# A change to a kernel

A Trainium2 kernel in raw Bass. Each change is traced through the code before it is run; then its result is given, and at the end why.

## The inputs

From the reference program:

~~~python
D_MODEL = 1024
BATCH = 1
SEQ = 256
DEPTH = 2
DEC_BATCH = 8
DEC_SEQ = 4
PAST_LEN = 2048
PAGE_SIZE = 128
N_MIXERS = 2
N_CONV_LAYERS = (DEPTH + N_MIXERS - 1) // N_MIXERS
N_RET_LAYERS = DEPTH // N_MIXERS
CONV_DIM = D_MODEL
CONV_WIDTH = 3
RET_HEADS = 4
RET_DK = D_MODEL // RET_HEADS
RET_DV = 2 * RET_DK
RET_CHUNK = 128
ROPE_BASE = 10000.0
N_MEM = 256
XA_HEADS = 4
XA_DIM = D_MODEL // XA_HEADS
XA_WIDTH = XA_HEADS * XA_DIM
N_GROUPS = 4
EXPERTS_PER_GROUP = 8
N_EXPERTS = N_GROUPS * EXPERTS_PER_GROUP
TOP_K_IN_GROUP = 2
EXPERT_FF = 256
EPS = 1e-6
CONV_MIX_W = 3 * CONV_DIM
CONV_IN = CONV_MIX_W + XA_WIDTH
CONV_OUT_IN = CONV_DIM + XA_WIDTH
RET_MIX_W = 2 * RET_HEADS * RET_DK + 2 * RET_HEADS * RET_DV
RET_IN = RET_MIX_W + XA_WIDTH
RET_OUT_IN = RET_HEADS * RET_DV + XA_WIDTH
kernel_name = 'hybrid_conv_retention_hmoe_step'
_drawn_inputs = setup_inputs
def setup_inputs(seed: int = 0) -> dict:
    key = jax.random.key(seed)
    ks = jax.random.split(key, 24)
    f32 = jnp.float32
    def nrm(k, shape, scale):
        return jax.random.normal(k, shape, f32) * scale
    return {
        'x_prompt': nrm(ks[0], (BATCH, SEQ, D_MODEL), 1.0),
        'x_sample': nrm(ks[1], (DEC_BATCH, DEC_SEQ, D_MODEL), 1.0),
        'state_conv': nrm(ks[2], (N_CONV_LAYERS, DEC_BATCH, CONV_WIDTH - 1, CONV_DIM), 1.0),
        'state_ret': nrm(ks[3], (N_RET_LAYERS, DEC_BATCH, RET_HEADS, RET_DK, RET_DV), 0.25),
        'cache_mem_k': nrm(ks[4], (DEPTH, DEC_BATCH, N_MEM, XA_HEADS, XA_DIM), 1.0),
        'cache_mem_v': nrm(ks[5], (DEPTH, DEC_BATCH, N_MEM, XA_HEADS, XA_DIM), 1.0),
        'mem_prompt': nrm(ks[6], (BATCH, N_MEM, D_MODEL), 1.0),
        'norm_mix': 1.0 + nrm(ks[7], (DEPTH, D_MODEL), 0.02),
        'norm_ffn': 1.0 + nrm(ks[8], (DEPTH, D_MODEL), 0.02),
        'mem_norm': 1.0 + nrm(ks[9], (DEPTH, D_MODEL), 0.02),
        'w_mem_kv': nrm(ks[10], (DEPTH, D_MODEL, 2 * XA_WIDTH), D_MODEL ** -0.5),
        'conv_w_in': nrm(ks[11], (N_CONV_LAYERS, D_MODEL, CONV_IN), D_MODEL ** -0.5),
        'conv_w': nrm(ks[12], (N_CONV_LAYERS, CONV_WIDTH, CONV_DIM), CONV_WIDTH ** -0.5),
        'conv_w_out': nrm(ks[13], (N_CONV_LAYERS, CONV_OUT_IN, D_MODEL), CONV_OUT_IN ** -0.5),
        'ret_w_in': nrm(ks[14], (N_RET_LAYERS, D_MODEL, RET_IN), D_MODEL ** -0.5),
        'ret_gn': 1.0 + nrm(ks[15], (N_RET_LAYERS, RET_HEADS * RET_DV), 0.02),
        'ret_w_out': nrm(ks[16], (N_RET_LAYERS, RET_OUT_IN, D_MODEL), RET_OUT_IN ** -0.5),
        'moe_w_group': nrm(ks[17], (DEPTH, D_MODEL, N_GROUPS), D_MODEL ** -0.5),
        'moe_w_router': nrm(ks[18], (DEPTH, D_MODEL, N_EXPERTS), D_MODEL ** -0.5),
        'moe_w_gate_up': nrm(ks[19], (DEPTH, N_EXPERTS, D_MODEL, 2 * EXPERT_FF), D_MODEL ** -0.5),
        'moe_w_down': nrm(ks[20], (DEPTH, N_EXPERTS, EXPERT_FF, D_MODEL), EXPERT_FF ** -0.5),
        'final_norm': 1.0 + nrm(ks[21], (D_MODEL,), 0.02),
    }
def setup_inputs(seed=0):
    import zlib
    import numpy as np
    out = dict(_drawn_inputs(seed))
    spreads = {}
    factors = {'mem_norm': 2.768, 'ret_gn': 3.099, 'final_norm': 2.752}
    for name, (base, spread) in spreads.items():
        noise = np.random.default_rng([zlib.crc32(name.encode()), seed]).standard_normal(out[name].shape)
        drawn = base * np.exp(spread * noise) if base else spread * noise
        out[name] = __import__('jax').numpy.asarray(drawn.astype(out[name].dtype))
    for name, factor in factors.items():
        out[name] = (out[name] * factor).astype(out[name].dtype)
    return out
~~~

## The kernel

This version passes the check below. Parts that the changes do not touch are left out, as marked.

~~~python
from contextlib import ExitStack
import numpy as np
import concourse.bass as bass
from concourse import mybir
F32 = mybir.dt.float32
I32 = mybir.dt.int32
U32 = mybir.dt.uint32
ALU = mybir.AluOpType
ACT = mybir.ActivationFunctionType
AX = mybir.AxisListType
P = 128
D = 1024
KD = D // P
TP, NB, NS = 256, 8, 4
TD = NB * NS
T = TP + TD
# ... lines 17 to 30 left out
PACKS = NE // PK
# ... lines 32 to 49 left out
SEQ_B = ([x for h in range(H) for x in [("rin", 3 * h + c) for c in range(3)] + [("st", 2 * h + f) for f in range(2)]]
         + [("rin", 12), ("rin", 13)]
# ... lines 52 to 57 left out
def constant_columns():
    cols = [("ident", P), ("ones", P), ("tri", P), ("iota", NE), ("cos", T), ("sin", T),
# ... lines 60 to 66 left out
def parameter_columns():
    cols = [("mix0", 8), ("mix1", 8), ("ffn0", 8), ("ffn1", 8), ("mem0", 8), ("mem1", 8), ("final", 8),
# ... lines 69 to 76 left out
def build(nc, a):
    with ExitStack() as ctx:
# ... lines 79 to 81 left out
        def S(name):
            if name not in sems:
                sems[name] = ctx.enter_context(nc.semaphore(name))
            return sems[name]
        ring = sb("ring", R * SLOT)
        cst = sb("cst", NCC)
        par = sb("par", NPC)
        xT_ = sb("xT", KD * T)
        hT_ = sb("hT", KD * T)
        small = sb("small", 96)
        arena = sb("arena", 20992)
        bank = [ctx.enter_context(nc.psum_tensor(f"bank{i}", [P, 512], F32)) for i in range(8)]
        def C(name, rows=P):
            o, w = CC[name]
            return cst[0:rows, o:o + w]
        def G(name):
            o, w = PC[name]
            return par[:, o:o + w]
        def ar(off, n):
            return arena[:, off:off + n]
        def v3(ap, k):
            return ap.rearrange("p (k t) -> p k t", k=k)
        HM1, KTO, VO, SQO, CATO, PHO, QMO = 0, 2048, 4096, 6144, 8448, 15360, 18688
        xT, hT = v3(xT_[:, :], KD), v3(hT_[:, :], KD)
        hm1 = v3(ar(HM1, KD * NM), KD)
        KT = v3(ar(KTO, 2048), 8)
        V = v3(ar(VO, 2048), 2)
        sq = v3(ar(SQO, KD * T), KD)
        cat = v3(ar(CATO, 24 * T), 24)
        memT = v3(ar(CATO, KD * NM), KD)
        hm0 = v3(ar(CATO + 2048, KD * NM), KD)
        qx = v3(ar(PHO, 8 * T), 8)
        qm_ = ar(QMO, 8 * T)
        qm = v3(qm_, 8)
        qm_diag = qm.rearrange("p h (b x) -> p h b x", x=TD + NS)[:, :, :, 0:NS]
        c_sb = [ar(SQO + 288 * i, T) for i in range(2)]
        full = [ar(SQO + 576 + 306 * i, 306) for i in range(2)]
        yc = [ar(SQO + 1188 + 288 * i, T) for i in range(2)]
        stc = v3(ar(PHO + 2304, 128), 8)
        cvp = v3(ar(PHO + 2432, 16), 8)
        cvs = v3(ar(PHO + 2448, 128), 8)
        Pm = [hT_[:, 256 * i:256 * i + 256] for i in range(2)]
        PT = [v3(hT_[:, 512 + 512 * i:1024 + 512 * i], 2) for i in range(2)]
        od = hT_[:, 1536:1792]
        mx, nb_, rs, rr = (small[:, 9 * i:9 * i + 9] for i in range(4))
        qTh, kTh = v3(ar(PHO, 576), 2), v3(ar(PHO + 576, 576), 2)
        vtok = v3(ar(PHO + 2304, 1024), 2)
        s1, on = v3(ar(HM1, 1024), 2), v3(ar(HM1 + 1024, 1024), 2)
# ... lines 130 to 135 stand in the diff
        th = [ar(SQO + 1184 + 288 * i, T) for i in range(2)]
        bn6, mv, gv = small[:, 36:48], small[:, 48:52], small[:, 52:56]
        idle = small[0:1, 62:63]
        nrm = ar(PHO + 2752, 576)
        ms, rstd = nrm[:, 0:288], nrm[:, 288:576]
        ro = [PHO]
        def rt(n, dt=F32):
            x = ar(ro[0], n)
            ro[0] += n
            return x if dt == F32 else x.bitcast(dt)
        rl = v3(rt(108), 3)
        lgp, gm8, em8, e8 = (v3(rt(24), 3) for _ in range(4))
        gi8, ei8 = (v3(rt(24, U32), 3) for _ in range(2))
        g4 = v3(rt(12), 3)
        gf, ng, ne, gs, es, fr = (rt(3) for _ in range(6))
        pen = v3(rt(12), 3)
        lem = rt(96).rearrange("p (b g e) -> p b g e", b=3, g=NG)
        ef, pe2, idxf = (v3(rt(6), 3) for _ in range(3))
        oh = rt(192).rearrange("p (b k e) -> p b k e", b=3, k=2)
        prod = rt(192).rearrange("p (b k e) -> p b k e", b=3, k=2)
        M, Gm = v3(rt(96), 3), v3(rt(96), 3)
        cmx, cgt, npf = rt(1), rt(PASSES - 1), rt(1)
        rk = v3(rt(3 * NE), 3)
        wr_sb = rt(288)
        npass = small[:, 60:62].bitcast(I32)
        ROUTE = 1408
        assert ro[0] <= PHO + ROUTE and PHO + ROUTE + SLOT <= 20992
        htok = [ar(CATO + 1024 * i, 1024) for i in range(3)]
        yo = ar(CATO + 3072, 1024)
        onehot = ar(SQO, 3 * P).rearrange("p (b c s) -> p b c s", b=3, c=PK)
        gated = ar(SQO + 384, 3 * P).rearrange("p (b c s) -> p b c s", b=3, c=PK)
        onehot_m, gated_m = v3(ar(SQO, 3 * P), 3), v3(ar(SQO + 384, 3 * P), 3)
        act_, tg = ar(SQO + 768, FF), ar(SQO + 1024, FF)
        actT = v3(ar(SQO + 1280, FF), 2)
        GT = ar(SQO + (KD - 1) * T, T)
        xgT, xg = v3(ar(CATO + 4096, 1024), KD), ar(CATO + 5120, 1024)
        xgT_x, xg_x = v3(ar(HM1, 1024), KD), ar(HM1 + 1024, 1024)
        def slot(s):
            return ring[:, s * SLOT:(s + 1) * SLOT]
        def landed(eng, name):
            n = AT[name]
            eng.wait_ge(S(f"landed{n % R}"), 16 * (n // R + 1))
            return slot(n % R)
        def beside(name):
# ... lines 180 to 182 left out
            if kind == 3:
                return hT_[:, 0:half], ar(HM1, half)
            return ar(o[kind], half), ar(o[kind] + half, half)
# ... lines 186 to 194 left out
        NORM = {"mem": 0, "mix0": 1, "ffn0": 2, "mix1": 3, "ffn1": 4, "final": 5}
        COLLECTED = {"mix0": 0, "ffn0": 1, "ffn1": 2}
        NORM_DONE = {"mem": 16, "mix0": 24, "ffn0": 32, "mix1": 40, "ffn1": 48, "final": 56}
        def wait_used(eng, name):
# ... lines 199 to 203 left out
            sem, v = {"kv0": ("kv_sum", 2 * (c + 1)), "kv1": ("kv_sum", 8 + 2 * (c + 1)),
                      "cin": ("cin_sum", 4 * (c + 1)), "rin": ("rin_sum", 4 * (c + 1)),
# ... lines 206 to 211 left out
        def _(sp):
# ... lines 213 to 225 left out
            def spill(L):
                sp.wait_ge(S(f"npass{L}"), 1)
                more = sp.value_load(npass[0:1, L:L + 1], min_val=0, max_val=PASSES - 1)
                with sp.If(more > 0):
                    sp.wait_ge(S("y_added"), KD * PACKS * (L + 1))
                    with sp.Fori(0, more) as p:
                        with sp.Fori(0, PACKS) as i:
                            sp.wait_ge(S(f"spill_dve{L}"), p * (STEP_DVE * PACKS) + i * STEP_DVE + SPILL_DVE["began"])
                            for j in range(SPILL):
                                src = a["gu"][bass.ds(i * 4 + (L * 4 * PACKS + j), 1)] if j < 4 else \
                                    a["dn"][bass.ds(i * 2 + (L * 2 * PACKS + j - 4), 1)]
                                sp.dma_start(slot(j), src.rearrange("a p n -> p (a n)")) \
                                  .then_inc(S(f"spill_landed{L}"), 16)
                    sp.wait_ge(S(f"spilled{L}"), 1)
            def load_beside(name):
# ... lines 241 to 247 left out
                if kind in (0, 2):
                    sp.wait_ge(S("conv_stored"), 32)
                    sp.wait_ge(S("normed"), NORM_DONE[f"ffn{l}"])
# ... lines 251 to 253 left out
                src, dst = source(name), beside(name)
                for q in range(2):
                    sp.dma_start(dst[q], src[:, q * (SLOT // 2):(q + 1) * (SLOT // 2)]).then_inc(S(f"beside{kind}"), 16)
            for name in SEQ:
# ... lines 258 to 263 left out
                src = source(name)
                sp.dma_start(slot(n % R)[:, 0:src.shape[1]], src).then_inc(S(f"landed{n % R}"), 16)
                if n == 0:
                    sp.dma_start(xT, a["xT"]).then_inc(S("x_in"), 16)
# ... lines 268 to 270 left out
        def _(pe):
            def norm_sum(name, n):
                if name in COLLECTED:
                    pe.wait_ge(S("squares_added"), COLLECTED[name] + 1)
                for k in (0, KD - 1) if name in COLLECTED else range(KD):
                    pe.wait_ge(S("squared"), KD * NORM[name] + k + 1)
                    mm = pe.matmul(bank[7][:, 0:n], C("ones"), sq[:, k, 0:n], start=(k == 0), stop=(k == KD - 1))
                mm.then_inc(S("sumsq"), 1)
            KV_BANKS = ((0, 1, 2, 3, 4, 5, 6, 7), (4, 7, 0, 1, 4, 7, 4, 7))
            def memory_kv(i, j):
                c, mb = divmod(j, 2)
                src = (hm0, hm1)[i]
                w = v3(landed(pe, (f"kv{i}", c)), KD)
                if c < 2:
                    for o in range(2):
                        f = (2 * mb + o) * P
                        for k in range(KD):
                            if i == 0 and j == 0 and o == 0:
                                pe.wait_ge(S("normed"), k + 1)
                            mm = pe.matmul(bank[KV_BANKS[i][j]][:, o * NM:(o + 1) * NM], w[:, k, f:f + P],
                                           src[:, k, :], start=(k == 0), stop=(k == KD - 1), skip_group_check=True)
                    mm.then_inc(S("kv_sum"), 1)
                    return
                for k in range(KD):
                    mm = pe.matmul(bank[KV_BANKS[i][j]][:, :], src[:, k, mb * P:(mb + 1) * P], w[:, k, :],
                                   start=(k == 0), stop=(k == KD - 1))
                mm.then_inc(S("kv_sum"), 1)
            def attention(i):
# ... lines 299 to 319 left out
                def turn(j):
# ... lines 321 to 325 left out
                    for mb in range(2):
                        mm = pe.transpose(bank[3 + j % 2][:, mb * P:(mb + 1) * P], Pm[j % 2][:, mb * P:(mb + 1) * P],
                                          C("ident"))
# ... lines 329 to 363 left out
                for dt in range(2):
                    mm = pe.transpose(bank[0][:, dt * P:(dt + 1) * P], od[:, dt * P:(dt + 1) * P], C("ident"))
                mm.then_inc(S("od_turned"), 1)
            def project_out(i, kt):
# ... lines 368 to 378 left out
                norm_sum(f"ffn{i}", T)
            def route(i):
                pe.wait_ge(S("router_in"), 16 * (i + 1))
                wr = v3(wr_sb, KD)
                for b, (t0, n) in enumerate(BLK):
                    for k in range(KD):
                        if b == 0:
                            pe.wait_ge(S("normed"), NORM_DONE[f"ffn{i}"] - KD + k + 1)
                        mm = pe.matmul(bank[6][0:n, b * 36:b * 36 + 36], hT[:, k, t0:t0 + n], wr[:, k, :],
                                       start=(k == 0), stop=(k == KD - 1))
                mm.then_inc(S("logits"), 1)
                for j in range(6):
# ... lines 391 to 394 left out
                    for k in range(4):
                        mm = pe.transpose(bank[j % 4][0:n, k * P:(k + 1) * P], hT[:, 4 * half + k, t0:t0 + n],
                                          C("ident"))
# ... lines 398 to 401 left out
                for b in range(3):
                    for bb in range(b + 1):
                        mm = pe.matmul(bank[5][:, b * NE:(b + 1) * NE], C("tri") if bb == b else C("ones"),
                                       M[:, bb, :], start=(bb == 0), stop=(bb == b))
                for bb in range(3):
                    mm = pe.matmul(bank[5][:, 3 * NE:4 * NE], C("ones"), M[:, bb, :], start=(bb == 0), stop=(bb == 2))
# ... lines 408 to 445 left out
            def turn_gates():
                for b, (t0, n) in enumerate(BLK):
                    mm = pe.transpose(bank[7][:, t0:t0 + n], gated_m[0:n, b, :], C("ident", n)[:, 0:n])
                return mm
            def turn_act():
                for f in range(2):
                    mm = pe.transpose(bank[3][:, f * P:(f + 1) * P], act_[:, f * P:(f + 1) * P], C("ident"))
                return mm
            def turn_picked(n, src):
                for k in range(4):
                    mm = pe.transpose(bank[n][:, k * P:(k + 1) * P], src[:, (4 * n + k) * P:(4 * n + k + 1) * P],
                                      C("ident"))
# ... lines 458 to 460 left out
            def experts(L):
# ... lines 462 to 469 left out
                def combine(i):
# ... lines 471 to 473 left out
                    for o in range(KD):
                        if o == 1:
                            pe.wait_ge(S("actT_out"), PACKS * L + min(i + 2, PACKS))
                        if o >= 3:
                            pe.wait_ge(S("y_added"), KD * PACKS * L + KD * i + o - 2)
# ... lines 479 to 481 left out
                for i in range(PACKS):
# ... lines 483 to 487 left out
                    if i >= 2:
                        pe.wait_ge(S("y_added"), KD * PACKS * L + KD * (i - 1))
# ... lines 490 to 499 left out
                    pe.wait_ge(S("gated"), PACKS * L + i + 1)
                    if i:
                        pe.wait_ge(S("gt_out"), PACKS * L + i)
                    turn_gates().then_inc(S("gt_turned"), 1)
                    pe.wait_ge(S("act_ready"), PACKS * L + i + 1)
                    turn_act().then_inc(S("act_turned"), 1)
                    if i:
                        combine(i - 1)
                    if i + 1 < PACKS:
                        turn_x(i + 1)
                    pe.wait_ge(S("actT_out"), PACKS * L + i + 1)
                    for n in range(2):
                        down_half(n, landed(pe, ("dn", (L, i, n)))).then_inc(S("y_sum"), 1)
                combine(PACKS - 1)
                with pe.If(more > 0):
                    pe.wait_ge(S("y_added"), KD * PACKS * L + KD * PACKS)
                    with pe.Fori(0, more) as p:
                        with pe.Fori(0, PACKS) as i:
                            it = p * PACKS + i
                            pe.wait_ge(S(f"spill_dve{L}"), it * STEP_DVE + SPILL_DVE["selected"])
                            picked(onehot_m, bank).then_inc(S(f"spill_pe{L}"), 1)
                            pe.wait_ge(S(f"spill_dve{L}"), it * STEP_DVE + SPILL_DVE["x_out"])
                            turn_picked(0, xg_x)
                            turn_picked(1, xg_x).then_inc(S(f"spill_pe{L}"), 1)
                            pe.wait_ge(S(f"spill_dve{L}"), it * STEP_DVE + SPILL_DVE["xt_out"])
                            for c in range(4):
                                pe.wait_ge(S(f"spill_landed{L}"), it * (16 * SPILL) + 16 * SPILL)
                                mm = gate_up_chunk(c, halves(slot(c)), xgT_x)
                            mm.then_inc(S(f"spill_pe{L}"), 1)
                            pe.wait_ge(S(f"spill_dve{L}"), it * STEP_DVE + SPILL_DVE["gated"])
                            turn_gates().then_inc(S(f"spill_pe{L}"), 1)
                            pe.wait_ge(S(f"spill_dve{L}"), it * STEP_DVE + SPILL_DVE["act"])
                            turn_act().then_inc(S(f"spill_pe{L}"), 1)
                            pe.wait_ge(S(f"spill_dve{L}"), it * STEP_DVE + SPILL_DVE["actT_out"])
                            for n in range(2):
                                mm = down_half(n, slot(4 + n))
                            mm.then_inc(S(f"spill_pe{L}"), 1)
                            pe.wait_ge(S(f"spill_dve{L}"), it * STEP_DVE + SPILL_DVE["gates_out"])
                            pe.wait_ge(S(f"spill_dve{L}"), it * STEP_DVE + SPILL_DVE["rows_out"])
                            for o in range(KD):
                                if o >= 3:
# ... lines 541 to 557 stand in the diff
            for j in range(4):
                memory_kv(0, j)
            norm_sum("mix0", T)
            for j in range(4, 8):
                if j == 7:
                    pe.wait_ge(S("ms_out"), 2)
                memory_kv(0, j)
            pe.wait_ge(S("kt_out"), 4)
            pe.wait_ge(S("v_out"), 4)
            pe.wait_ge(S("normed"), NORM_DONE["mix0"])
            def conv_drained(c, o):
                if c >= 2 and o == 0:
                    pe.wait_ge(S("conv_out"), c - 1)
                    pe.wait_ge(S("qx_out0"), c - 1)
            for c in range(8):
                project_in("cin", c, hT, conv_drained)
            pe.wait_ge(S("conv_out"), 8)
            pe.wait_ge(S("qx_out0"), 8)
            attention(0)
            project_out(0, 16)
            pe.wait_ge(S("ms_out"), 3)
# ... lines 579 to 586 stand in the diff
                pe.wait_ge(S("kvar_ready"), 2 * h + half + 1)
                pe.wait_ge(S("r_vdec"), h + 1)
                if n == 0 and h + 1 < H:
                    pe.wait_ge(S("roped"), h + 2)
                elif n == 0:
                    pe.wait_ge(S("qx_out1"), 1)
                for j in range(4):
                    if n:
                        pe.wait_ge(S("d_state"), 16 * h + 4 * (n - 1) + j + 1)
                    g = slice(32 * j, 32 * j + 32)
                    pe.matmul(bank[j][:, :], kvar[half][g, dt * P:(dt + 1) * P], vdec[g, :],
                              start=True, stop=True).then_inc(S("d_add"), 1)
            def query_drained(c, o):
                h = c // 3
                if h and o < 2:
                    pe.wait_ge(S("r_gg"), 4 * (h - 1) + 3 + o)
                elif h:
                    pe.wait_ge(S("r_s1out"), 2 * (h - 1) + o - 1)
                if h and o == 2:
                    fold_outputs(h - 1)
            def fold_outputs(h):
                pe.wait_ge(S("d_ocr"), h + 1)
                pe.wait_ge(S("r_std"), h + 1)
                pe.matmul(bank[4][32 * h:32 * h + 32, :], C("fold")[:, 0:TD], ocr, start=True, stop=True,
                          skip_group_check=True).then_inc(S("d_fold"), 1)
            def values(h):
                w = v3(landed(pe, ("rin", 3 * h + 1)), KD)
                if h:
                    pe.wait_ge(S("d_odec"), h)
                for b in range(2):
                    if h and b:
                        pe.wait_ge(S("r_head"), h)
                    for k in range(KD):
                        mm = pe.matmul(bank[4 + b][:, :], hT[:, k, b * P:(b + 1) * P], w[:, k, :],
                                       start=(k == 0), stop=(k == KD - 1))
                        if k == KD - 1:
                            mm.then_inc(S("rin_sum"), 1)
                        if h and (b, k) in QUAD_AFTER:
                            state_quad(h - 1, QUAD_AFTER[(b, k)])
                for k in range(KD):
                    g = slice(32 * (k % 4), 32 * (k % 4) + 32)
                    mm = pe.matmul(bank[6][g, :], hT[:, k, dec_t], w[:, k, :], start=(k < 4), stop=(k >= 4),
                                   skip_group_check=True)
                mm.then_inc(S("rin_sum"), 2)
            def keys_and_scores(h):
# ... lines 632 to 634 left out
                for c in range(2):
                    for dt in range(2):
                        mm = pe.transpose(bank[7][:, (2 * c + dt) * P:(2 * c + dt + 1) * P],
                                          kTh[:, dt, c * P:(c + 1) * P], C("ident"))
# ... lines 639 to 654 left out
                for dt in range(2):
                    for j in range(4):
                        mm = pe.matmul(bank[5][32 * j:32 * j + 32, dt * P:(dt + 1) * P], kTh[:, dt, dec_t],
                                       C("ident"), start=True, stop=True, skip_group_check=True)
                mm.then_inc(S("r_dec"), 1)
                pe.wait_ge(S("r_vpart"), h + 1)
                pe.matmul(bank[6][:, :], C("fold"), ocr, start=True, stop=True).then_inc(S("r_vfold"), 1)
            def gate_drained(c, o):
                h = c // 3
                if o < 2 and h:
                    pe.wait_ge(S("d_state"), 16 * (h - 1) + 13 + o)
                elif o >= 2:
                    pe.wait_ge(S("r_gg"), 4 * h + o - 1)
                if o == 2:
                    retention(h)
            def retention(h):
                pe.wait_ge(S("r_ktail"), 2 * h + 2)
                if h:
                    pe.wait_ge(S("d_state"), 16 * h)
                for dt in range(2):
                    for c in range(2):
                        mm = pe.matmul(bank[2 + dt][:, :], ktail[:, c, dt * P:(dt + 1) * P], vtok[:, c, :],
                                       start=(c == 0), stop=(c == 1))
                    mm.then_inc(S("r_s1"), 1)
                pe.wait_ge(S("r_st"), h + 1)
                pe.wait_ge(S("kvar_ready"), 2 * h + 2)
                pe.matmul(bank[5][:, :], ST[:, 0:P], vtok[:, 0, :], start=True, stop=True).then_inc(S("r_o"), 1)
                pe.wait_ge(S("r_vdec"), h + 1)
                for c in range(2):
                    mm = pe.matmul(bank[6][:, :], ST[:, (1 + c) * P:(2 + c) * P], vtok[:, c, :],
                                   start=(c == 0), stop=(c == 1))
                mm.then_inc(S("r_o"), 1)
            def cross_states(h):
                for f in range(2):
                    st = landed(pe, ("st", 2 * h + f)).rearrange("p (j d n) -> p j d n", j=4, d=2)
                    for dt in range(2):
                        for j in range(4):
                            b = 4 * f + j
                            pe.matmul(bank[7][32 * j:32 * j + 32, :], qm[:, 2 * h + dt, 32 * b:32 * b + 32],
                                      st[:, j, dt, :], start=(f == 0 and dt == 0), stop=(j > 0 and f == 1 and dt == 1),
                                      skip_group_check=True)
                pe.wait_ge(S("r_std"), h + 1)
                g = slice(32 * h, 32 * h + 32)
                pe.matmul(bank[7][0:TD, :], STd[g, :], vdec[g, :], start=False, stop=True,
                          skip_group_check=True).then_inc(S("d_cross"), 1)
            def turn_outputs(h):
                for c in range(2):
                    pe.wait_ge(S("r_normed"), 2 * h + c + 1)
                    for e in range(4):
# ... lines 704 to 710 stand in the diff
                project_in("rin", 3 * h + 2, hT, gate_drained)
                cross_states(h)
                turn_outputs(h)
                project_in("rin", 3 * h + 3, hT, query_drained)
            def last_drained(c, o):
                if o == 0:
                    pe.wait_ge(S("d_odec"), H)
                    state_quad(H - 1, 0)
                elif o == 1:
                    pe.wait_ge(S("r_head"), H)
                    state_quad(H - 1, 1)
                else:
                    if o == 2:
                        pe.wait_ge(S("r_normed"), 9)
                        for e in range(4):
                            mm = pe.transpose(bank[7][:, e * P:(e + 1) * P], on[:, 0, e * P:(e + 1) * P], C("ident"))
                        mm.then_inc(S("r_oturn"), 1)
                    pe.wait_ge(S("qx_out1"), o)
                    state_quad(H - 1, o)
            project_in("rin", 13, hT, last_drained)
            pe.wait_ge(S("qx_out1"), 5)
            pe.wait_ge(S("d_state"), 64)
            pe.wait_ge(S("d_out"), 1)
            attention(1)
            project_out(1, 24)
            pe.wait_ge(S("ms_out"), 5)
            route(1)
            experts(1)
            norm_sum("final", T)
        @block.scalar
        def _(act):
            def squares(name, src, n, ready):
                if NORM[name]:
                    act.wait_ge(S("sumsq"), NORM[name])
                act.activation(idle, C("eps")[0:1, :], ACT.Sqrt)
                for k in range(KD):
                    ready(k)
                    act.activation(sq[:, k, 0:n], src[:, k, :], ACT.Square).then_inc(S("squared"), 1)
                act.wait_ge(S("sumsq"), NORM[name] + 1)
                if NORM[name]:
                    act.wait_ge(S("normed"), NORM_DONE[name] - (16 if name == "mem" else 8))
                act.activation(ms[:, 0:n], bank[7][:, 0:n], ACT.Sqrt, scale=1.0 / D, bias=C("eps")) \
                   .then_inc(S("ms_out"), 1)
                if name in ("ffn0", "ffn1"):
                    act.activation(idle, C("eps")[0:1, :], ACT.Exp)
# ... lines 756 to 785 left out
            def attention(i):
                act.wait_ge(S("normed"), NORM_DONE[f"mix{i}"])
                act.activation(idle, C("eps")[0:1, :], ACT.Exp)
                for j in range(9):
# ... lines 790 to 792 left out
                    src = bank[0] if j == 0 else bank[1 + (j - 1) % 2]
                    act.activation(Pm[j % 2], src[:, 0:NM], ACT.Exp, bias=nb_[:, j:j + 1], scale=1.0 / 16,
# ... lines 795 to 860 left out
            squares("mix0", xT, T, lambda k: None)
# ... lines 862 to 870 left out
            squares("ffn0", xT, T, lambda k: act.wait_ge(S("res_add"), k + 1))
# ... lines 872 to 874 left out
            squares("mix1", xT, T, lambda k: act.wait_ge(S("y_added"), KD * (PACKS - 1) + k + 1))
            for h in range(H):
# ... lines 877 to 886 left out
                for o in range(4):
# ... lines 888 to 892 left out
                    act.activation(cat[:, 4 * h + o, :], bk, ACT.Copy, scale=G("gn")[:, 4 * h + o:4 * h + o + 1]) \
# ... lines 894 to 922 left out
            squares("ffn1", xT, T, lambda k: act.wait_ge(S("res_add"), 8 + k + 1))
            route(1)
            experts(1)
            squares("final", xT, T, lambda k: act.wait_ge(S("y_added"), KD * PACKS + KD * (PACKS - 1) + k + 1))
        @block.vector
        def _(dve):
            def V_(ins):
                chain(dve, "vector_chain", ins)
            def add_square(name, n, k):
                if k < 1 or k == KD - 1:
                    return
                dve.wait_ge(S("squared"), KD * NORM[name] + k + 1)
# ... lines 935 to 939 left out
            def norm(name, src, dests, n):
                dve.wait_ge(S("ms_out"), NORM[name] + 1)
                V_(dve.reciprocal(rstd[:, 0:n], ms[:, 0:n]))
                for dst, gname in dests:
                    for k in range(KD):
                        dve.scalar_tensor_tensor(out=dst[:, k, :], in0=src[:, k, :], scalar=G(gname)[:, k:k + 1],
                                                 in1=rstd[:, 0:n], op0=ALU.mult, op1=ALU.mult) \
                           .then_inc(S("normed"), 1)
# ... lines 948 to 952 left out
            def attention(i, xo):
                qd = qx[:, :, TP:T].rearrange("p h (b s) -> p h b s", s=NS)
                dve.tensor_copy(qm_diag, qd).then_inc(S("qmask_x"), 1)
                def maximum(j):
# ... lines 957 to 960 left out
                    src = bank[0] if j == 0 else bank[1 + (j - 1) % 2]
                    V_(dve.tensor_reduce(mx[:, j:j + 1], src[:, 0:NM], AX.X, ALU.max))
                    dve.tensor_scalar(nb_[:, j:j + 1], mx[:, j:j + 1], -1.0 / 16, None, ALU.mult) \
                       .then_inc(S("neg_max"), 1)
                def normalise(j):
                    dve.wait_ge(S("exp_done"), 9 * i + j + 1)
                    V_(dve.reciprocal(rr[:, j:j + 1], rs[:, j:j + 1]))
                    dve.tensor_scalar(Pm[j % 2], Pm[j % 2], rr[:, j:j + 1], None, ALU.mult).then_inc(S("p_ready"), 1)
# ... lines 969 to 1000 left out
            def residual(i):
                for o in range(KD):
                    dve.wait_ge(S("proj"), 8 * i + o + 1)
                    dve.tensor_tensor(xT[:, o, :], xT[:, o, :], bank[1 + o % 4][:, 0:T], ALU.add) \
                       .then_inc(S("res_add"), 1)
                    add_square(f"ffn{i}", T, o - 1)
            def route(i):
# ... lines 1008 to 1016 left out
                dve.tensor_scalar(ng, gm8[:, :, 0], -1.0, None, ALU.mult).then_inc(S("g_max"), 1)
                V_(dve.tensor_copy(gf, gi8[:, :, 0]))
                V_(dve.tensor_tensor(pen, C("iota")[:, 0:NG].unsqueeze(1).to_broadcast([P, 3, NG]),
                                     gf.unsqueeze(2).to_broadcast([P, 3, NG]), ALU.is_equal))
                V_(dve.tensor_scalar(pen, pen, -1.0, BIG, ALU.add, ALU.mult))
# ... lines 1022 to 1028 left out
                dve.tensor_scalar(ne, em8[:, :, 0], -1.0, None, ALU.mult).then_inc(S("e_max"), 1)
                V_(dve.tensor_copy(ef, ei8[:, :, 0:2]))
                for k in range(2):
                    V_(dve.tensor_tensor(oh[:, :, k, :], C("iota").unsqueeze(1).to_broadcast([P, 3, NE]),
                                         ef[:, :, k].unsqueeze(2).to_broadcast([P, 3, NE]), ALU.is_equal))
                V_(dve.tensor_tensor(M, oh[:, :, 0, :], oh[:, :, 1, :], ALU.add))
                dve.tensor_tensor(M, M, C("valid").unsqueeze(2).to_broadcast([P, 3, NE]), ALU.mult) \
# ... lines 1036 to 1038 left out
                V_(dve.reciprocal(es, es))
                V_(dve.tensor_tensor(pe2, e8[:, :, 0:2], es.unsqueeze(2).to_broadcast([P, 3, 2]), ALU.mult))
                V_(dve.tensor_tensor(fr, pe2[:, :, 0], pe2[:, :, 1], ALU.add))
                V_(dve.tensor_tensor(fr, fr, gs, ALU.mult))
                V_(dve.reciprocal(fr, fr))
                V_(dve.tensor_scalar(fr, fr, 0.5, None, ALU.mult))
                V_(dve.tensor_tensor(pe2, pe2, fr.unsqueeze(2).to_broadcast([P, 3, 2]), ALU.mult))
                for k in range(2):
                    V_(dve.tensor_tensor(prod[:, :, k, :], oh[:, :, k, :],
                                         pe2[:, :, k].unsqueeze(2).to_broadcast([P, 3, NE]), ALU.mult))
                V_(dve.tensor_tensor(Gm, prod[:, :, 0, :], prod[:, :, 1, :], ALU.add))
                dve.wait_ge(S("ranks"), i + 1)
                V_(dve.scalar_tensor_tensor(out=rk, in0=v3(bank[5][:, 0:96], 3), scalar=1.0, in1=M,
                                            op0=ALU.add, op1=ALU.mult))
            def passes_known(i):
                V_(dve.tensor_reduce(cmx[0:1, :], bank[5][0:1, 96:128], AX.X, ALU.max))
                V_(dve.tensor_scalar(cgt[0:1, :], C("thr")[0:1, :], cmx[0:1, 0:1], None, ALU.is_lt))
                V_(dve.tensor_reduce(npf[0:1, :], cgt[0:1, :], AX.X, ALU.add))
                dve.tensor_copy(npass[0:1, i:i + 1], npf[0:1, :]).then_inc(S(f"npass{i}"), 1)
            def chosen_slots(e):
                return dve.tensor_tensor(onehot, C("slots").unsqueeze(1).unsqueeze(1).to_broadcast([P, 3, PK, CAP]),
                                         rk[:, :, bass.ds(e, PK)].unsqueeze(3).to_broadcast([P, 3, PK, CAP]),
                                         ALU.is_equal)
            def slot_gates(e):
                return dve.tensor_tensor(gated, onehot,
                                         Gm[:, :, bass.ds(e, PK)].unsqueeze(3).to_broadcast([P, 3, PK, CAP]), ALU.mult)
            def silu_up(done):
                done(dve.scalar_tensor_tensor(out=tg, in0=tg, scalar=1.0, in1=bank[2][:, 0:FF],
                                              op0=ALU.add, op1=ALU.mult))
                return dve.tensor_tensor(act_, tg, bank[2][:, FF:2 * FF], ALU.mult)
            def add_rows(o):
                return dve.tensor_tensor(xT[:, o, :], xT[:, o, :], bank[2 + o % 3][:, 0:T], ALU.add)
            def experts(L):
# ... lines 1072 to 1082 left out
                def add_pack(i):
                    for o in range(KD):
                        dve.wait_ge(S("spread"), KD * PACKS * L + KD * i + o + 1)
                        add_rows(o).then_inc(S("y_added"), 1)
# ... lines 1087 to 1115 left out
                with dve.If(more > 0):
                    dve.wait_ge(S("y_added"), KD * PACKS * L + KD * PACKS)
# ... lines 1118 to 1152 left out
            def group_norm(srcs, dests, ready, h):
# ... lines 1154 to 1160 left out
                V_(dve.tensor_scalar(gv[:, 2:2 + n], gv[:, 0:n], 0.5, None, ALU.mult))
                for q in range(n):
                    dve.tensor_scalar(dests[q], srcs[q], mv[:, 2 * q:2 * q + 1], gv[:, 2 + q:3 + q],
                                      ALU.subtract, ALU.mult).then_inc(S("r_normed"), 1)
            def states_out(h, n):
# ... lines 1166 to 1169 left out
                for j in range(4):
                    dve.wait_ge(S("d_add"), 16 * h + 4 * n + j + 1)
                    dve.scalar_tensor_tensor(out=st[:, j, dt, :], in0=st[:, j, dt, :],
                                             scalar=float(np.exp(NS * LOGG[h])), in1=bank[j][:, :],
                                             op0=ALU.mult, op1=ALU.add).then_inc(S("d_state"), 1)
            dve.wait_ge(S("const_in"), 32)
            dve.wait_ge(S("mem_in"), 16)
            norm("mem", memT, ((hm0, "mem0"), (hm1, "mem1")), NM)
            dve.wait_ge(S("x_in"), 16)
            for k in range(KD):
                add_square("mix0", T, k)
            norm("mix0", xT, ((hT, "mix0"),), T)
            memory_kv()
            V_(dve.memset(qm_, 0.0))
            for c in range(8):
                bk = [bank[4 * (c % 2) + o][:, 0:T] for o in range(4)]
                f, y = full[c % 2], yc[c % 2]
                fd = f[:, 258:306].rearrange("p (b t) -> p b t", b=NB)
                yd = y[:, TP:T].rearrange("p (b t) -> p b t", b=NB)
                if c == 0:
                    dve.wait_ge(S("states_in"), 16)
                dve.memset(f[:, 0:2], 0.0)
                dve.tensor_copy(fd[:, :, 0:2], stc[:, c, :].rearrange("p (b t) -> p b t", b=NB))
                dve.wait_ge(S("c_out"), c + 1)
                dve.wait_ge(S("cin_sum"), 4 * c + 2)
                dve.tensor_tensor(f[:, 2:258], c_sb[c % 2][:, 0:TP], bk[1][:, 0:TP], ALU.mult)
                V_(dve.tensor_tensor(fd[:, :, 2:6], c_sb[c % 2][:, TP:T].rearrange("p (b t) -> p b t", b=NB),
                                     bk[1][:, TP:T].rearrange("p (b t) -> p b t", b=NB), ALU.mult))
                w = G("cw")[:, 3 * c:3 * c + 3]
                dve.tensor_scalar(y[:, 0:TP], f[:, 0:TP], w[:, 0:1], None, ALU.mult)
                V_(dve.tensor_scalar(yd, fd[:, :, 0:4], w[:, 0:1], None, ALU.mult))
                for q in (1, 2):
                    dve.scalar_tensor_tensor(out=y[:, 0:TP], in0=f[:, q:TP + q], scalar=w[:, q:q + 1],
                                             in1=y[:, 0:TP], op0=ALU.mult, op1=ALU.add)
                    V_(dve.scalar_tensor_tensor(out=yd, in0=fd[:, :, q:q + 4], scalar=w[:, q:q + 1], in1=yd,
                                                op0=ALU.mult, op1=ALU.add))
                dve.tensor_copy(cvp[:, c, :], f[:, 256:258])
                dve.tensor_copy(cvs[:, c, :].rearrange("p (b t) -> p b t", b=NB), fd[:, :, 4:6])
                dve.wait_ge(S("cin_sum"), 4 * c + 3)
                dve.tensor_tensor(cat[:, c, :], y, bk[2], ALU.mult).then_inc(S("conv_out"), 1)
            dve.wait_ge(S("conv_out"), 8)
            dve.wait_ge(S("qx_out0"), 8)
            attention(0, 8)
            residual(0)
# ... lines 1214 to 1224 stand in the diff
                    V_(dve.tensor_tensor(rot, bk[n + 1], sin, ALU.mult))
                    V_(dve.tensor_tensor(dst[:, 0, :], dst[:, 0, :], rot, ALU.subtract))
                    V_(dve.tensor_tensor(dst[:, 1, :], bk[n], sin, ALU.mult))
                    V_(dve.tensor_tensor(rot, bk[n + 1], cos, ALU.mult))
                    V_(dve.tensor_tensor(dst[:, 1, :], dst[:, 1, :], rot, ALU.add))
                inner = C("inner")[:, h * NS:(h + 1) * NS]
                for dt in range(2):
                    ins = dve.tensor_tensor(qm_diag[:, 2 * h + dt],
                                            qTh[:, dt, TP:T].rearrange("p (b s) -> p b s", s=NS),
                                            inner.unsqueeze(1).to_broadcast([P, NB, NS]), ALU.mult)
                    if dt == 0:
                        V_(ins)
                ins.then_inc(S("roped"), 1)
            def gate(n):
                dve.wait_ge(S("r_tanh"), n + 1)
                dve.wait_ge(S("r_gg"), n + 1)
                dve.scalar_tensor_tensor(out=cat[:, n, :], in0=th[n % 2], scalar=1.0, in1=cat[:, n, :],
                                         op0=ALU.add, op1=ALU.mult).then_inc(S("r_gate"), 1)
            for h in range(H):
                rope(h)
                if h:
                    for n in range(4):
                        states_out(h - 1, n)
                dve.wait_ge(S("r_kturn"), h + 1)
                for c in range(2):
                    dve.tensor_scalar(ktail[:, c, :], bank[7][:, c * 256:(c + 1) * 256],
                                      C("tail")[:, 2 * h + c:2 * h + c + 1], None, ALU.mult).then_inc(S("r_ktail"), 1)
                dve.wait_ge(S("r_scores"), h + 1)
                decay = C("decay")[:, 2 * h * P:2 * (h + 1) * P]
                V_(dve.tensor_tensor(ST[:, 0:2 * P], bank[4][:, 0:2 * P], decay, ALU.mult))
                dve.tensor_tensor(ST[:, 2 * P:3 * P], bank[4][:, 2 * P:3 * P], decay[:, 0:P], ALU.mult) \
                   .then_inc(S("r_st"), 1)
                g = slice(32 * h, 32 * h + 32)
                dve.tensor_tensor(STd[g, :], bank[4][g, 3 * P:3 * P + TD], C("dmask")[g, :], ALU.mult).then_inc(S("r_std"), 1)
                dve.wait_ge(S("r_dec"), h + 1)
                for f in range(2):
                    dve.tensor_scalar(kvar[f], bank[5][:, 0:256], C("kvm")[:, 2 * h + f:2 * h + f + 1], None,
                                      ALU.mult).then_inc(S("kvar_ready"), 1)
                gate(4 * h)
                gate(4 * h + 1)
                group_norm([bank[5][:, :], bank[6][:, :]], [on[:, 0, :], on[:, 1, :]],
# ... lines 1266 to 1269 left out
                for q in range(2):
                    dve.wait_ge(S("r_oturn"), 2 * h + q + 1)
                    dst = cat[:, 4 * h:4 * h + 4, q * P:(q + 1) * P]
                    ins = dve.tensor_tensor(dst, dst, v3(bank[5 + q][:, :], 4), ALU.mult)
# ... lines 1274 to 1280 left out
            for e in range(4):
                dst = cat[:, 0:16, TP:T].rearrange("p (h e) t -> p h e t", e=4)[:, :, e, :]
                ins = dve.tensor_tensor(dst, dst, bank[7][:, e * P:(e + 1) * P].rearrange("p (h t) -> p h t", h=H),
                                        ALU.mult)
# ... lines 1285 to 1292 left out
            norm("ffn1", xT, ((hT, "ffn1"),), T)
            route(1)
            experts(1)
            norm("final", xT, ((hT, "final"),), T)
        @block.gpsimd
        def _(pool):
# ... lines 1299 to 1306 left out
            def experts(L):
                pool.wait_ge(S(f"npass{L}"), 1)
                more = pool.value_load(npass[0:1, L:L + 1], min_val=0, max_val=PASSES - 1)
                pool.wait_ge(S("y_added"), KD * PACKS * L + KD * PACKS)
# ... lines 1311 to 1321 left out
            for h in range(H):
                pool.wait_ge(S("r_var"), h + 1)
                pool.tensor_tensor(gv[:, 0:2], mv[:, 1:4:2], C("neghalf"), ALU.pow).then_inc(S("r_pow"), 1)
# ... lines 1325 to 1327 left out
            pool.tensor_tensor(gv[:, 0:1], mv[:, 1:2], C("neghalf")[:, 0:1], ALU.pow).then_inc(S("r_pow"), 1)
            route(1)
            experts(1)
            for q in range(2):
                ks = slice(4 * q, 4 * q + 4)
                pool.wait_ge(S("normed"), NORM_DONE["final"] - 4 + 4 * q)
                pool.dma_start(a["out_y"][:, ks], hT[:, ks]).then_inc(S("y_stored"), 16)
# ... lines 1335 to 1350 left out
def constants():
# ... lines 1352 to 1365 left out
    put("cos", np.cos(ang))
    put("sin", np.sin(ang))
# ... lines 1368 to 1391 left out
def lay_out(x):
    o = {"cst": constants()}
    o["xT"] = feature_major(np.concatenate([x["x_prompt"][0], x["x_sample"].reshape(TD, D)]), KD)
# ... lines 1395 to 1409 left out
    o["rin"] = tiles(np.concatenate(heads + [w[:, 6144:]], 1), KD, 4)
    for h in range(H):
        o["rin"][3 * h + 1] = heads[4 * h + 2].reshape(KD, P, DV).transpose(1, 0, 2).reshape(P, SLOT)
# ... lines 1413 to 1450 left out
~~~

## The check

Each version is built for the chip and then run in the instruction-level simulator with its race detector on. The run must end, and the outputs must be finite and agree with the reference within bounds. A version can fail by a data race, a semaphore race, a deadlock, NaN or inf, wrong values, a read of memory that it has not written, or a refusal by the build. The simulator fills memory that was never written with NaN and refuses most reads of bytes that still belong to an earlier tile.

## Change 1, to the kernel above

~~~diff
--- before.py
+++ after.py
@@ -130,6 +130,8 @@
         ktail, ST = v3(ar(SQO, 512), 2), ar(SQO + 512, 384)
         rot = ar(SQO + 896, 288)
         dec = CATO + 16 * T
+        early = v3(ar(CATO + 0, KD * T), KD)
+        cosr, sinr = ar(SQO + 1184, T), ar(SQO + 1472, T)
         vdec, odec, ocr = ar(dec, 512), ar(dec + 512, 512), ar(dec + 1024, 512)
         kvar = [ar(dec + 1536 + 256 * i, 256) for i in range(2)]
         STd = ar(dec + 2048, TD)
@@ -541,17 +543,19 @@
                                     pe.wait_ge(S(f"spill_dve{L}"), it * STEP_DVE + (SPILL_DVE["rows_out"] + o - 2))
                                 spread(o).then_inc(S(f"spill_pe{L}"), 1)
                             pe.wait_ge(S(f"spill_dve{L}"), it * STEP_DVE + SPILL_DVE["added"])
-            def project_in(name, c, src, drained, normed=None):
+            def project_in(name, c, src, drained):
                 outs = rin_banks(c) if name == "rin" else [bank[4 * (c % 2) + o][:, 0:T] for o in range(4)]
                 w = landed(pe, (name, c)).rearrange("p (o k n) -> p o k n", o=4, k=KD)
                 for o in range(4):
                     drained(c, o)
                     for k in range(KD):
-                        if normed and o == 0:
-                            pe.wait_ge(S("normed"), normed - KD + k + 1)
+                        if src is early and o == 0:
+                            pe.wait_ge(S("early"), k + 1)
                         mm = pe.matmul(outs[o], w[:, o, k, :], src[:, k, :],
                                        start=(k == 0), stop=(k == KD - 1))
                     mm.then_inc(S(name + "_sum"), 1)
+                    if src is early and o == 0:
+                        norm_sum("mix1", T)
             pe.wait_ge(S("const_in"), 32)
             norm_sum("mem", NM)
             pe.wait_ge(S("ms_out"), 1)
@@ -579,8 +583,6 @@
             route(0)
             experts(0)
             pe.wait_ge(S("values1_out"), 4)
-            norm_sum("mix1", T)
-            pe.wait_ge(S("ms_out"), 4)
             dec_t = slice(TP, T)
             def state_quad(h, n):
                 half, dt = divmod(n, 2)
@@ -704,7 +706,8 @@
                         mm = pe.transpose(bank[5 + c][:, e * P:(e + 1) * P], on[:, c, e * P:(e + 1) * P], C("ident"))
                     mm.then_inc(S("r_oturn"), 1)
             QUAD_AFTER = {(0, 7): 0, (1, 3): 1, (1, 7): 2}
-            project_in("rin", 0, hT, query_drained, normed=NORM_DONE["mix1"])
+            project_in("rin", 0, early, query_drained)
+            pe.wait_ge(S("normed"), NORM_DONE["mix1"])
             for h in range(H):
                 values(h)
                 keys_and_scores(h)
@@ -1214,11 +1217,22 @@
             norm("ffn0", xT, ((hT, "ffn0"),), T)
             route(0)
             experts(0)
-            norm("mix1", xT, ((hT, "mix1"),), T)
+            for k in range(KD):
+                dve.tensor_scalar(early[:, k, :], xT[:, k, :], G("mix1")[:, k:k + 1], None, ALU.mult) \
+                   .then_inc(S("early"), 1)
             V_(dve.memset(qm_, 0.0))
-            cos, sin = C("cos"), C("sin")
+            dve.wait_ge(S("ms_out"), NORM["mix1"] + 1)
+            V_(dve.reciprocal(rstd, ms))
+            dve.tensor_tensor(cosr, C("cos"), rstd, ALU.mult).then_inc(S("turned_cos"), 1)
+            dve.tensor_tensor(sinr, C("sin"), rstd, ALU.mult).then_inc(S("turned_cos"), 1)
+            dve.wait_ge(S("early"), KD)
+            for k in range(KD):
+                dve.tensor_tensor(hT[:, k, :], early[:, k, :], rstd, ALU.mult).then_inc(S("normed"), 1)
             def rope(h):
                 bk = rin_banks(3 * h)
+                cos, sin = (C("cos"), C("sin")) if h else (cosr, sinr)
+                if h == 0:
+                    dve.wait_ge(S("turned_cos"), 2)
                 for n, dst in ((0, qTh), (2, kTh)):
                     dve.wait_ge(S("rin_sum"), 12 * h + n + 2)
                     V_(dve.tensor_tensor(dst[:, 0, :], bk[n], cos, ALU.mult))
~~~

### Trace

1. The hunks, in order.
 - Layout: `early` takes arena 8448 to 10752 (CATO plus 8*288). `cosr` is SQO+1184..1472 and `sinr` is SQO+1472..1760.
 - `project_in`: the `normed` argument goes. With `src is early`, o == 0 waits `early` >= k+1, and `norm_sum("mix1", T)` (bank 7, `sumsq`) follows the o == 0 group.
 - TensorE: `norm_sum("mix1")` and the wait `ms_out` >= 4 go from before the projection.
 - TensorE: rin 0 reads `early`, then `normed` >= 40 is waited.
 - VectorE: `norm("mix1")` becomes 8 multiplies into `early`, the `qm_` memset, the `ms_out` >= 4 wait, the reciprocal, two table products and 8 products into `hT`.
 - `rope(0)` uses `cosr` and `sinr` after `turned_cos` >= 2.

2. Is the algebra kept? The projection is linear and rstd is one factor per token column. `rope` reads banks n and n+1 for n = 0 and 2, so both q and k of head 0 pass through `cosr` and `sinr`, which carry rstd. Heads 1 to 3 and the values use `hT` = early*rstd, the old value. `ms` and `rstd` are each 288 wide, equal to T. No value error here.

3. Does `early` overwrite a live tile? `htok` fills CATO..CATO+3072, so `early` covers `htok[0]`, `htok[1]` and 256 columns of `htok[2]`. TensorE reads `htok` in the row picking of each pack, before that pack's spread. VectorE's last `add_pack` waits `spread` for all eight outputs. Matmuls complete in program order, as the Trainium skill's TensorE page states, so those reads are over. `yo` starts at CATO+3072, beyond `early`. The later writer of `cat[:, 0]` is the ScalarE copy of a gate bank, which follows TensorE's `normed` >= 40 and so the last VectorE read of `early`. Closed.

4. Do `cosr` and `sinr` collide with `sq`? They cover parts of chunks 4, 5 and 6 (1152..2016). VectorE writes them after `dve.wait_ge(S("ms_out"), NORM["mix1"] + 1)`, value 4. ScalarE raises that only after `sumsq` >= 4, so TensorE has read all eight chunks. `rot` ends at 1184, exactly where `cosr` begins. `th[0]` and `th[1]` are the same bytes as the tables; their writer needs the gate projection, which TensorE issues after `keys_and_scores(0)`, whose transposes need `kTh`. Its opening waits are left out, but the old code needed the same edge on `roped` for `kTh`. No new fault shows.

5. `rstd` lies in PHO+3040..3328, inside `vtok` (PHO+2304..3328). `vtok` is filled after `values(0)`, and that follows `pe.wait_ge(S("normed"), NORM_DONE["mix1"])`. `normed` reaches 32+8 = 40 after the last `hT` product. That settles it.

6. The `qm_` memset now precedes the `ms_out` wait. Its bytes are PHO+3328 on, which the assertion on `PHO + ROUTE + SLOT` suggests may lie under side-loaded expert weights. Any TensorE read of layer 0 weights comes before the last spread, which VectorE has awaited. A new load for layer 1 waits on later work. No conflict can be shown.

7. Banks for rin 0 without the `ms_out` wait. The drain waits imply query banks 0 to 3. Banks 2, 3 and 4 were read by `add_rows`; `early` >= 1 is raised after all eight adds on the in-order VectorE queue. Bank 7 takes the norm sum while banks 0 to 3 take queries, so no open group is cleared. The next writer of bank 7 is `keys_and_scores`, after `normed` >= 40, which implies ScalarE's bank 7 read is done.

8. Can the new order lock? At o == 0 TensorE needs `early` 1 to 8, which VectorE raises with no wait on `ms_out`. `norm_sum` needs `squared` 8*3+k+1, which ScalarE raises from `y_added`. Then `sumsq` 4, `ms_out` 4, the tables, `normed` 40. No cycle. `sumsq` is still the fourth increment.

9. VectorE's own dependencies inside the new block. `V_(dve.reciprocal(rstd, ms))` precedes the tables. `hT` reads `early` after `dve.wait_ge(S("early"), KD)`. `rope(0)` waits `turned_cos` >= 2. Each of these has a semaphore wait between a VectorE write and a VectorE read.

10. Is the same true of the first new read? `dve.tensor_scalar(early[:, k, :], xT[:, k, :], ...)` reads `xT`, last written by `add_rows(o).then_inc(S("y_added"), 1)` on the same engine. The old reader came after `ms_out` >= 4, and ScalarE had waited `y_added` up to 8*PACKS for its squares, so the old read was ordered. The new loop stands before that wait.

11. Does another wait cover it? In the last pack VectorE waits `spread` 8*(PACKS-1)+o+1 before each add. TensorE waits, for o >= 3, `y_added` >= base+o-2. For o = 7 that is base+5. Thus the last `spread` wait implies adds 0 to 4 are complete, and chunks 0 to 4 of `xT` are ordered for the new reads.

12. Chunks 5, 6 and 7 by hand. Add 5 raises base+6, add 6 base+7, add 7 base+8. The printed wait for base+8 on VectorE is `dve.wait_ge(S("y_added"), KD * PACKS * L + KD * PACKS)`, but it sits inside `with dve.If(more > 0)` and is skipped when no spill is needed. In the new loop no instruction waits; k = 5 reads `xT[:, 5]` with only issue order behind it. The Trainium skill's VectorE page says the pipeline drain does not make a same-engine read after write safe and that a semaphore is needed; it also reports that one intervening op removed the measured staleness. Intervening ops exist here, so chip values may survive, but no semaphore orders the accesses. The kernel otherwise orders such pairs with `V_`, a self wait or, as in step 10, a wait on another engine that had waited for the write.

13. Could the left-out tail of VectorE's `experts` hold a chained instruction after the last `add_pack`? Those lines are not printed. The explicit `y_added` wait at the head of the conditional fits a tail without one, though it does not prove it.

14. Step 6 stands, and the semaphore counts have single writers: `early` and `turned_cos` come only from VectorE. No mixed increments show.

15. Weighing. Arithmetic, overlaps, banks and the wait graph close. The open item is the VectorE read of `xT` chunks 5 to 7 just after the in-place adds on the path with no spill. It is met near the start of the new block, in its first loop. The forecast is a data race reported there, with the unseen tail of `experts` as the main chance of a pass.

Verdict before the run: it fails with a data race (chance of passing: 37 in 100).

### Result

The version failed with a data race.

~~~text
RaceCondition: Single-core race (core 0)
READ(xT) without proper synchronization with prior op WRITE(xT) which is DVE instruction #380, but this READ is only synchronized with DVE instructions through #379.
Prior Instruction I-6334 : DVE TensorTensor wait:S[spread]>=62 out=[dt.float32@xT_set+1440:[[2304, 128], [1, 288]]] in=[dt.float32@xT_set+1440:[[2304, 128], [1, 288]], dt.float32@bank4_set:[[512, 128], [1, 288]]] op=AluOpType.add  update:S[y_added]++1
Current Instruction I-6464 : DVE TensorScalarPtr out=[dt.float32@arena_set+9888:[[20992, 128], [1, 288]]] in=[dt.float32@xT_set+1440:[[2304, 128], [1, 288]], dt.float32@par_set+13:[[96, 128], [1, 1]]] op0=AluOpType.mult reverse0=False op1=AluOpType.bypass reverse1=False apply_transpose=False is_tensor_scalar_addr=False is_scalar_tensor_tensor=False is_tensor_tensor_scan=False negate_second_output=False  update:S[early]++1
~~~

## Trying a fix

Steps 10 to 12 found this fault. Column 1440 is 5*288, chunk 5 of `xT`; the write is #380, with `spread` >= 62 = 8*7+5+1, while the read by `early` is synchronized only through #379. The repair tried here puts VectorE behind `y_added` >= `KD * PACKS` before the loop.

~~~diff
--- before.py
+++ after.py
@@ -1218,4 +1218,5 @@
             route(0)
             experts(0)
+            dve.wait_ge(S("y_added"), KD * PACKS)
             for k in range(KD):
                 dve.tensor_scalar(early[:, k, :], xT[:, k, :], G("mix1")[:, k:k + 1], None, ALU.mult) \
~~~

Layer 0 raises `y_added` exactly `KD * PACKS` = 64 times, all issued before the wait, so it covers chunks 5 to 7, leaves no increment uncounted and cannot lock. It also puts the last `add_rows` bank reads before `early` >= 1. Layer 1 increments come later on the same engine. The remaining risk is a second fault over the bytes of `early` or `cosr`, or in the left-out spill tail; neither shows in the printed code, so a pass is likely. Chance of passing: 84 in 100.

The patched version passed the check.

The run confirms the cause and the repair on the simulated path; the patched version was not run on a chip. When a spill is taken, its own adds to `xT` are paced by `spill_dve0` and not by the 64 counts of `y_added`, so their order before the new reads rests on left-out lines. The patch cures the fault and keeps the whole change. Its single wait also holds the multiply of chunk 0 until the add of chunk 7 is complete; waits for `KD * (PACKS - 1) + k + 1` inside the loop would order each chunk more finely, but no run tested them. The printed code shows no other place to mend.

## Why change 1 failed

A VectorE read of what VectorE wrote needs a semaphore wait that reaches the writer or an explicit drain; the message asks that the read be synchronized with the prior write. Before the change, `ms_out` >= 4 supplied it: ScalarE raises that only after squares whose waits on `y_added` run up to 64.

On a chip, the Trainium skill's VectorE page also asks for that semaphore, yet it measured that one intervening VectorE op removes the staleness. Seven VectorE ops stand between each of the adds 5 to 7 and its read, so stale data is unlikely there (not run).

The trace in hindsight. The forecast was right, and steps 10 to 12 decided it.

The message also settles the doubt of step 13: no chained instruction in the unseen tail of `experts` covered add 5.

Step 6 rested partly on left-out load lines ("A new load for layer 1 waits on later work"), step 4 on the unseen opening of `keys_and_scores`, and step 7 on the unprinted `rin_banks`. The patched version leaves all these places as they were, and the simulator raised nothing there.

To carry over. When a same-engine read is moved ahead of a wait on another engine, work out which of the preceding writes the remaining waits prove complete. Pacing waits that lag the writer, here `y_added` at o-2, leave the last few uncovered.
